# A change to a kernel

A Trainium2 kernel in Tile for eight cores. Each change is traced through the code before it is run; then its result is given, and at the end why.

## The inputs

From the reference program:

~~~python
D_MODEL = 1024
BATCH = 1
SEQ = 1024
DEPTH = 1
HG_HEADS = 8
HG_EXPAND = 128
HG_KEY_DIM = HG_HEADS * HG_EXPAND
HG_VAL_DIM = D_MODEL
HG_HEAD_V = HG_VAL_DIM // HG_HEADS
HG_CHUNK = 64
ATT_Q_HEADS = 16
ATT_KV_HEADS = 4
ATT_HEAD_DIM = 64
ATT_GROUP = ATT_Q_HEADS // ATT_KV_HEADS
ATT_WIDTH = ATT_Q_HEADS * ATT_HEAD_DIM
KV_WIDTH = ATT_KV_HEADS * ATT_HEAD_DIM
WINDOW = 128
ATT_BLOCK = WINDOW
EPS = 1e-6
IN_SIZES = [
    HG_KEY_DIM,
    HG_KEY_DIM,
    HG_VAL_DIM,
    HG_VAL_DIM,
    ATT_WIDTH,
    KV_WIDTH,
    KV_WIDTH,
    ATT_WIDTH,
    D_MODEL,
    D_MODEL,
]
D_IN = sum(IN_SIZES)
SPLIT_POINTS = [int(s) for s in np.cumsum(IN_SIZES)[:-1]]
kernel_name = "hybrid_hgrn2_swa_sink_gated_block"
_drawn_inputs = setup_float32
def setup_float32(seed: int = 0) -> dict:
    key = jax.random.key(0)
    ks = jax.random.split(key, 12)
    f32 = jnp.float32
    return {
        "x": jax.random.normal(ks[0], (BATCH, SEQ, D_MODEL), f32),
        "norm_w": 1.0 + 0.02 * jax.random.normal(ks[1], (DEPTH, D_MODEL), f32),
        "w_in": jax.random.normal(ks[2], (DEPTH, D_MODEL, D_IN), f32) * D_MODEL ** -0.5,
        "hgrn_lower_bound": 0.1 * jax.random.normal(ks[3], (DEPTH + 1, HG_KEY_DIM), f32),
        "hgrn_norm_w": 1.0 + 0.02 * jax.random.normal(ks[4], (DEPTH, HG_VAL_DIM), f32),
        "w_branch_hgrn": jax.random.normal(ks[5], (DEPTH, HG_VAL_DIM, D_MODEL), f32) * HG_VAL_DIM ** -0.5,
        "attn_sinks": 0.5 * jax.random.normal(ks[6], (DEPTH, ATT_Q_HEADS), f32),
        "w_branch_attn": jax.random.normal(ks[7], (DEPTH, ATT_WIDTH, D_MODEL), f32) * ATT_WIDTH ** -0.5,
        "w_out": jax.random.normal(ks[8], (DEPTH, D_MODEL, D_MODEL), f32) * D_MODEL ** -0.5,
        "final_norm_w": 1.0 + 0.02 * jax.random.normal(ks[9], (D_MODEL,), f32),
    }
def setup_float32(seed=0):
    import zlib
    import numpy as np
    out = dict(_drawn_inputs(seed))
    spreads = {}
    factors = {'norm_w': 5.613,
     'hgrn_lower_bound': 8.0,
     'hgrn_norm_w': 28.027,
     'attn_sinks': 64.0,
     'final_norm_w': 8.117}
    for name, (base, spread) in spreads.items():
        noise = np.random.default_rng([zlib.crc32(name.encode()), seed]).standard_normal(out[name].shape)
        drawn = base * np.exp(spread * noise) if base else spread * noise
        out[name] = __import__('jax').numpy.asarray(drawn.astype(out[name].dtype))
    for name, factor in factors.items():
        out[name] = (out[name] * factor).astype(out[name].dtype)
    return out
def setup_inputs():
    return {k: jnp.asarray(v).astype(jnp.bfloat16) for k, v in setup_float32(0).items()}
~~~

## The kernel

This version passes the check below. Parts that the changes do not touch are left out, as marked.

~~~python
from contextlib import ExitStack
import numpy as np
import ml_dtypes
import concourse.bass as bass
from concourse import mybir
from concourse.kernels.custom_comms.mesh import tile_mesh_alltoall_device
from concourse.libnrt import PhysicalAddress, get_dma_mask_from_physical, logical_to_physical_core_id
BF = mybir.dt.bfloat16
F32 = mybir.dt.float32
U8 = mybir.dt.uint8
AF = mybir.ActivationFunctionType
ALU = mybir.AluOpType
AX = mybir.AxisListType
GROUPS = [list(range(8))]
ALL = ("core_a", "core_b", "hbm")
EPS = 1e-6
F_MIN = 2.0 ** -62
PE, ACT, DVE, POOL = "PE", "ACT", "DVE", "POOL"
HOP = 0.2
TABLE = 1.28
class Planner:
    def __init__(self, slots):
        self.free = {PE: 0.0, ACT: 0.0, DVE: 0.0, POOL: 0.0}
        self.slots = {k: [0.0] * v for k, v in slots.items()}
        self.done = {}
        self.chains = []
        self.table = "S"
    def add(self, prio, gen):
        self.chains.append([prio, gen, 0.0, None])
    def event(self, name, at):
        self.done[name] = at
    def start(self, head, ready):
        t = max(self.free[head["eng"]], ready) if "eng" in head else ready
        for n in head.get("need", ()):
            if n not in self.done:
                return None
            t = max(t, self.done[n])
        if "alloc" in head:
            if len(self.slots[head["alloc"]]) < head.get("count", 1):
                return None
            t = max(t, sorted(self.slots[head["alloc"]])[head.get("count", 1) - 1])
        tab = head.get("table")
        if tab and self.table not in tab:
            t += TABLE
        return t
    def run(self):
        for c in self.chains:
            c[3] = next(c[1], None)
        while True:
            best = None
            for c in self.chains:
                if c[3] is None:
                    continue
                t = self.start(c[3], c[2])
                if t is not None:
                    key = (round(t / 0.15), c[0], t)
                    if best is None or key < best[0]:
                        best = (key, c, t)
            if best is None:
                left = [c[3] for c in self.chains if c[3] is not None]
                assert not left, left
                return
            _, c, t = best
            head = c[3]
            if "alloc" in head:
                sl = self.slots[head["alloc"]]
                for _ in range(head.get("count", 1)):
                    sl.remove(min(sl))
            tab = head.get("table")
            if tab and self.table not in tab:
                self.table = tab[0]
            c[3] = next(c[1], None)
            end = t + head["cost"]
            if "eng" in head:
                self.free[head["eng"]] = end
            after = end + head.get("lag", HOP)
            if not head.get("loose"):
                c[2] = after
            if "free" in head:
                self.slots[head["free"]].extend([after] * head.get("count_free", 1))
            if "set" in head:
                self.done[head["set"]] = after
def step(eng, cost, **kw):
    return dict(eng=eng, cost=cost, **kw)
HQ, HF, HI, HG, AQ, AK, AV, AG, MH, MA = 0, 1024, 2048, 3072, 4096, 5120, 5376, 5632, 6656, 7680
def input_shard_spec():
    return {
        "hgrn_lower_bound": (None, ALL),
        "hgrn_norm_w": (None, ALL),
        "attn_sinks": (None, ALL),
    }
def block_masks():
    t = np.arange(32)[None, :]
    s = np.arange(128)[:, None] % 32
    out = []
    for L in (16, 8, 4):
        out.append((t // (2 * L) == s // (2 * L)) & ((t // L) % 2 == 1) & ((s // L) % 2 == 0))
    out.append((t // 4 == s // 4) & (s <= t))
    return np.stack(out, 1).astype(np.uint8)
def kernel(tc, ins, outs):
# ... lines 101 to 105 left out
    c_masks = nc.inline_tensor(block_masks().reshape(128, 128), name="c_masks")
    half = np.arange(128) % 64
    c_pairs = nc.inline_tensor(((half[:, None] == half[None, :]) / 1024.0).astype(np.float32), name="c_pairs")
    tri = np.tril(np.ones((128, 128)))
    c_tri8 = nc.inline_tensor(tri.astype(np.uint8), name="c_tri8")
    c_tritb = nc.inline_tensor(tri.T.astype(ml_dtypes.bfloat16), name="c_tritb")
    with (
        tc.sbuf_pool(name="sb", bufs=1) as sb,
        tc.sbuf_pool(name="wk", bufs=2) as wk,
        tc.psum_pool(name="ps", bufs=1) as ps,
    ):
        def mm_tile(name):
            return ps.tile([128, 512], F32, name=name, tag="mm", bufs=3)
        def ax_tile(name, dt=F32):
            return ps.tile([128, 512 if dt == F32 else 1024], dt, name=name, tag="ax", bufs=3)
        def at_tile(name, dt=F32):
            return ps.tile([128, 512 if dt == F32 else 1024], dt, name=name, tag="at", bufs=2)
        plan = Planner({"mm": 3, "ax": 3, "at": 2})
        nc.scalar.preload_act_table(AF.Sigmoid)
        xin = sb.tile([128, 8, 1024], BF, name="xin", tag="xin")
        clock = [1.15]
        def arrives(name, us):
            clock[0] += us
            plan.event(name, clock[0] + 1.0)
        def load_x(i):
            nc.sync.dma_start(xin[:, i, :], x[i * 128:(i + 1) * 128, :])
            arrives(f"x{i}", 0.78)
        wts = {}
        def load_w(nm, base):
            t = sb.tile([128, 8, 128], BF, name="w_" + nm)
            nc.sync.dma_start(t[:], w[:, bass.ds(pid * 128 + base, 128)].rearrange("(k p) c -> p k c", p=128))
            wts[nm] = t
            arrives("w_" + nm, 1.46)
        def load_c(nm, src, shape, dt, us=0.1, **kw):
            t = sb.tile(shape, dt, name=nm)
            nc.sync.dma_start(t[:], src, **kw)
            arrives(nm, us)
            return t
        load_x(0)
        idbf = load_c("idbf", c_idbf[:, :], [128, 128], BF, 0.18)
        nw8 = load_c("nw8", ins["norm_w"][0].rearrange("(k p) -> k p", p=128), [8, 128], BF, 0.01)
        load_x(1)
        pid = nc.sync.partition_id()
        load_w("hi", HI)
        load_x(2)
        load_x(3)
        load_w("hf", HF)
        load_x(4)
        lbt = load_c("lbt", ins["hgrn_lower_bound"][:, :], [2, 128], BF, 0.01)
        hnw1 = load_c("hnw1", ins["hgrn_norm_w"][:, :], [1, 128], BF, 0.01)
        load_x(5)
        load_x(6)
        load_x(7)
        wkv = sb.tile([128, 8, 128], BF, name="wkv")
        wts["kv"] = wkv
        kvo = (pid // 2) * 64
        nc.sync.dma_start(wkv[:, :, 0:64], w[:, bass.ds(kvo + AK, 64)].rearrange("(k p) c -> p k c", p=128))
        nc.sync.dma_start(wkv[:, :, 64:128], w[:, bass.ds(kvo + AV, 64)].rearrange("(k p) c -> p k c", p=128))
        arrives("w_kv", 1.46)
        load_w("aq", AQ)
        tri8 = load_c("tri8", c_tri8[:, :], [128, 128], U8)
        snk = load_c("snk", ins["attn_sinks"][0:1, :].to_broadcast([128, 2]), [128, 2], BF)
        load_w("hq", HQ)
        masks = sb.tile([128, 4, 32], U8, name="masks")
        nc.sync.dma_start(masks[:].rearrange("p a b -> p (a b)"), c_masks[:, :])
        tritb = load_c("tritb", c_tritb[:, :], [128, 128], BF, 0.3)
        load_w("ag", AG)
        load_w("hg", HG)
        load_w("mh", MH)
        load_w("ma", MA)
        wba = sb.tile([128, 8, 1024], BF, name="wba", tag="xin")
        wbh = sb.tile([128, 8, 1024], BF, name="wbh")
        wo = sb.tile([128, 8, 1024], BF, name="wo")
        xown = sb.tile([64, 2, 1024], BF, name="xown")
        id2 = sb.tile([64, 64], BF, name="id2")
        epst = sb.tile([128, 1], F32, name="epst")
        nc.gpsimd.memset(epst[:], EPS)
        fwh = sb.tile([128, 512], BF, name="fwh")
        fwb = sb.tile([128, 512], BF, name="fwb")
        pairs = sb.tile([128, 128], F32, name="pairs")
        def late_loads():
            nc.sync.dma_start(wba[:], ins["w_branch_attn"][0].rearrange("(k p) c -> p k c", p=128))
            nc.sync.dma_start(wbh[:], ins["w_branch_hgrn"][0].rearrange("(k p) c -> p k c", p=128))
            nc.sync.dma_start(wo[:], ins["w_out"][0].rearrange("(k p) c -> p k c", p=128))
            for h in range(2):
                nc.sync.dma_start(xown[:, h, :], x[bass.ds(pid * 64 + h * 512, 64), :])
            for c in range(2):
                nc.sync.dma_start(fwb[c * 64:(c + 1) * 64, :], ins["final_norm_w"][c * 512:(c + 1) * 512].unsqueeze(0).to_broadcast([64, 512]))
            nc.sync.dma_start(pairs[:], c_pairs[:, :])
        def tail_prep():
            yield step(DVE, 0.5, need=["cin0"], set="prep")
            nc.vector.tensor_scalar(fwh[:], fwb[:], 0.5, None, op0=ALU.mult)
            nc.vector.tensor_scalar(id2[:], idbf[0:64, 0:64], 2.0, None, op0=ALU.mult)
            yield step(ACT, 1.28, need=["gin", "oa0", "oa1", "on0", "on1"], set="sqrt")
            nc.scalar.preload_act_table(AF.Sqrt)
        mhalf = sb.tile([128, 8], F32, name="mhalf")
        nc.gpsimd.memset(mhalf[:], -0.5)
        St = sb.tile([128, 8, 128], BF, name="St")
        nc.gpsimd.memset(St[:], 0.0)
        S0 = sb.tile([128, 256], BF, name="S0")
        nc.gpsimd.memset(S0[:], 0.0)
        va = sb.tile([128, 9, 64], BF, name="va")
        nc.gpsimd.memset(va[:, 0, :], 0.0)
        nwx = sb.tile([128, 8, 128], BF, name="nwx")
        lb = sb.tile([128, 2], F32, name="lb")
        lbs = sb.tile([128, 2], F32, name="lbs")
        dlb = sb.tile([128, 1], F32, name="dlb")
        hnh = sb.tile([128, 1], F32, name="hnh")
        nsink = sb.tile([128, 2], F32, name="nsink")
        psink = sb.tile([128, 2], F32, name="psink")
        nc.gpsimd.tensor_scalar(nsink[:], snk[:], -1.0, None, op0=ALU.mult)
        nc.gpsimd.tensor_scalar(psink[:], snk[:], 1.0, None, op0=ALU.mult)
        def norm_weight():
            yield step(PE, 0.03, need=["nw8", "idbf"], alloc="ax")
            pc = ax_tile("pc", BF)
            nc.tensor.transpose(pc[:, 0:8], nw8[:], idbf[0:8, 0:8])
            yield step(DVE, 1.1, free="ax", set="nwx")
            nc.vector.tensor_copy(nwx[:], pc[:, 0:8].unsqueeze(2).to_broadcast([128, 8, 128]))
        def small():
            yield step(PE, 0.1, need=["lbt", "hnw1", "idbf"], alloc="ax")
            pc2 = ax_tile("pc2", BF)
            nc.tensor.transpose(pc2[:, 0:2], lbt[:], idbf[0:2, 0:2])
            nc.tensor.transpose(pc2[:, 2:3], hnw1[:], idbf[0:1, 0:1])
            yield step(DVE, 0.2, free="ax")
            nc.vector.tensor_copy(lbs[:], pc2[:, 0:2])
            nc.vector.tensor_sub(dlb[:], lbs[:, 0:1], lbs[:, 1:2])
            nc.vector.tensor_scalar(hnh[:], pc2[:, 2:3], 0.5, None, op0=ALU.mult)
            yield step(ACT, 0.2, table="S", set="lb")
            nc.scalar.activation(lb[:, 0:1], dlb[:], AF.Sigmoid)
            nc.scalar.activation(lb[:, 1:2], dlb[:], AF.Sigmoid, scale=-1.0)
        xnT = sb.tile([128, 8, 1024], BF, name="xnT", tag="xnT")
        def x_tile(i):
            yield step(ACT, 1.04, need=[f"x{i}"])
            sq = wk.tile([128, 1024], BF, name="sq", bufs=1)
            ss = wk.tile([128, 1], F32, name="ss", bufs=4)
            nc.scalar.activation(sq[:], xin[:, i, :], AF.Square, accum_out=ss[:])
            yield step(POOL, 0.8)
            ms = wk.tile([128, 1], F32, name="ms", bufs=1)
            nc.gpsimd.tensor_scalar(ms[:], ss[:], 1.0 / 1024, EPS, op0=ALU.mult, op1=ALU.add)
            rs = wk.tile([128, 1], F32, name="rs", bufs=4)
            nc.gpsimd.tensor_tensor(rs[:], ms[:], mhalf[:, 0:1], op=ALU.pow)
            yield step(DVE, 0.4)
            xs = wk.tile([128, 1024], BF, name="xs", tag="tmp", bufs=3)
            nc.vector.tensor_scalar(xs[:], xin[:, i, :], rs[:], None, op0=ALU.mult)
            tag = ("ax", "at")[i % 2]
            yield step(PE, 0.6, alloc=tag, need=["idbf"])
            pt = (ax_tile, at_tile)[i % 2]("pt", BF)
            for k in range(8):
                nc.tensor.transpose(pt[:, k * 128:(k + 1) * 128], xs[:, k * 128:(k + 1) * 128], idbf[:])
            yield step(DVE, 0.6, free=tag, set=f"xn{i}", need=["nwx"])
            nc.vector.tensor_mul(xnT[:, :, i * 128:(i + 1) * 128], pt[:].rearrange("p (k t) -> p k t", k=8), nwx[:])
        HS = [slice(0, 512), slice(512, 1024)]
        XN = [[f"xn{i}" for i in range(4)], [f"xn{i}" for i in range(4, 8)]]
        def proj(nm, half, box):
            wt = wts[nm]
            for k in range(0, 8, 2):
                if k == 0:
                    yield step(PE, 0.53, alloc="mm", need=XN[half] + ["w_" + nm], lag=0)
                    box.append(mm_tile("pj"))
                else:
                    yield step(PE, 0.53, lag=0 if k < 6 else HOP)
                for kk_ in (k, k + 1):
                    nc.tensor.matmul(box[0][:], wt[:, kk_, :], xnT[:, kk_, HS[half]], start=(kk_ == 0), stop=(kk_ == 7))
        def silu2(nm, half, dst, ev):
            box = []
            yield from proj(nm, half, box)
            p = box[0]
            yield step(ACT, 0.48, table="ES")
            th = wk.tile([128, 512], BF, name="th", bufs=3)
            nc.scalar.activation(th[:], p[:], AF.Tanh, scale=0.5)
            yield step(DVE, 0.6, free="mm", set=ev)
            nc.vector.scalar_tensor_tensor(dst, th[:], 1.0, p[:], op0=ALU.add, op1=ALU.mult)
        gl = sb.tile([128, 1024], F32, name="gl")
        kk = sb.tile([128, 1024], BF, name="kk")
        qq = sb.tile([128, 1024], BF, name="qq")
        u = sb.tile([128, 1024], F32, name="u", tag="u")
        def hf_half(h):
            box = []
            yield from proj("hf", h, box)
            p = box[0]
            yield step(ACT, 0.48, table="S", free="mm")
            sg = wk.tile([128, 512], F32, name="sg", tag="tmp", bufs=3)
            nc.scalar.activation(sg[:], p[:], AF.Sigmoid)
            yield step(DVE, 0.4, need=["lb"], set=f"u{h}")
            nc.vector.tensor_scalar(u[:, HS[h]], sg[:], F_MIN, lb[:, 1:2], op0=ALU.max, op1=ALU.mult)
            yield step(DVE, 0.4, set=f"kk{h}")
            nc.vector.tensor_scalar(kk[:, HS[h]], u[:, HS[h]], -1.0, lb[:, 1:2], op0=ALU.mult, op1=ALU.add)
        def log_f():
            for h in range(2):
                yield step(ACT, 0.61, need=["u0", "u1"], table="L", set=f"g{h}", lag=0.1)
                nc.scalar.activation(gl[:, HS[h]], u[:, HS[h]], AF.Ln, bias=lb[:, 0:1])
        vv = sb.tile([128, 8, 128], BF, name="vv")
        def hi_half(h):
            for j in range(4):
                i = h * 4 + j
                if j == 0:
                    yield step(PE, 0.53, alloc="mm", need=[f"xn{i}", "w_hi"], lag=0)
                    p = mm_tile("p_hi")
                else:
                    yield step(PE, 0.53, need=[f"xn{i}"], lag=0 if j < 3 else HOP)
                for k in range(8):
                    nc.tensor.matmul(p[:, j * 128:(j + 1) * 128], xnT[:, k, i * 128:(i + 1) * 128], wts["hi"][:, k, :], start=(k == 0), stop=(k == 7))
            yield step(ACT, 0.48, free="mm", set=f"vv{h}")
            nc.scalar.activation(vv[:, h * 4:(h + 1) * 4, :].rearrange("p a b -> p (a b)"), p[:], AF.Copy)
        kT = sb.tile([128, 1024], BF, name="kT")
        vT = sb.tile([128, 1024], BF, name="vT")
        qT = sb.tile([128, 1024], BF, name="qT")
        def kv_half(h):
            box = []
            yield from proj("kv", h, box)
            p = box[0]
            yield step(DVE, 0.6, set=f"kT{h}", lag=2.6, loose=1)
            nc.vector.tensor_copy(kT[0:64, HS[h]], p[0:64, :])
            nc.sync.dma_start(kT[64:128, HS[h]], kT[0:64, HS[h]])
            if h == 1:
                late_loads()
            yield step(ACT, 0.48, free="mm", set=f"vT{h}")
            nc.scalar.activation(vT[64:128, HS[h]], p[64:128, :], AF.Copy)
        def aq_half(h):
            box = []
            yield from proj("aq", h, box)
            yield step(ACT, 0.48, free="mm", set=f"qT{h}")
            nc.scalar.activation(qT[:, HS[h]], box[0][:], AF.Copy)
        bsb = []
        keep = sb.tile([128, 512], BF, name="keep")
        nc.gpsimd.memset(keep[:], 1.0)
        nc.gpsimd.memset(keep[:, 0:512:128], 0.0)
        E = sb.tile([128, 9, 1024], BF, name="E", tag="E")
        M = E
        kTok = sb.tile([128, 8, 128], BF, name="kTok")
        Sf = [sb.tile([128, 128], F32, name=f"Sf{c}") for c in range(8)]
        Sb = sb.tile([128, 8, 128], BF, name="Sb")
        on = sb.tile([128, 8, 128], BF, name="on")
        hss = sb.tile([128, 8], F32, name="hss")
        hrs = sb.tile([128, 8], F32, name="hrs")
        def par(ap, o, L):
            return ap.rearrange("p (n two l) -> p n two l", two=2, l=L)[:, :, o, :]
        def decays(h):
            yield step(DVE, 1.1, need=[f"g{h}", "kk0", "kk1"], set=f"b{h}")
            if h == 0:
                bsb.append(sb.tile([128, 1024], F32, name="bs", tag="u"))
            bs = bsb[0]
            nc.vector.tensor_tensor_scan(bs[:, HS[h]], keep[:], gl[:, HS[h]], 0.0, op0=ALU.mult, op1=ALU.add)
        def exps(h, eng, lo, levels):
            e = nc.gpsimd if eng == POOL else nc.vector
            hs = HS[h]
            cost = 1.2 if eng == POOL else 0.66
            for i, L in enumerate(levels):
                yield step(eng, cost, need=[f"b{h}"], lag=0 if i == 0 else HOP)
                if i == 0:
                    d = wk.tile([128, 2, 512], F32, name="d", tag="tmp", bufs=3)
                b = bsb[0][:, hs]
                if L == 128:
                    bv = b.rearrange("p (n l) -> p n l", l=128)
                    e.tensor_sub(d[:, i, :].rearrange("p (n l) -> p n l", l=128), bv[:, :, 127:128].to_broadcast([128, 4, 128]), bv)
                else:
                    mid = b.rearrange("p (n l) -> p n l", l=2 * L)[:, :, L - 1:L].to_broadcast([128, 256 // L, L])
                    e.tensor_sub(par(d[:, i, :], 0, L), mid, par(b, 0, L))
                    e.tensor_sub(par(d[:, i, :], 1, L), par(b, 1, L), mid)
            yield step(ACT, 1.04, table="E", set=f"E{lo}{h}")
            nc.scalar.activation(E[:, lo:lo + 2, hs], d[:], AF.Exp)
        def exps_direct(h):
            yield step(ACT, 0.61, table="E", need=[f"b{h}"], set=f"E0{h}", lag=0.1)
            nc.scalar.activation(E[:, 0, HS[h]], bsb[0][:, HS[h]], AF.Exp)
        def exps_base(h):
            hs = HS[h]
            yield step(POOL, 1.0, need=[f"b{h}"])
            d = wk.tile([128, 512], F32, name="d", tag="tmp", bufs=3)
            bv = bsb[0][:, hs].rearrange("p (n l) -> p n l", l=4)
            nc.gpsimd.tensor_sub(d[:].rearrange("p (n l) -> p n l", l=4), bv, bv[:, :, 1:2].to_broadcast([128, 128, 4]))
            yield step(ACT, 1.23, table="E", set=f"E7{h}")
            nc.scalar.activation(E[:, 7, hs], d[:], AF.Exp)
            nc.scalar.activation(E[:, 8, hs], d[:], AF.Exp, scale=-1.0)
        def states(h):
            hs = HS[h]
            cb = slice(h * 4, h * 4 + 4)
            yield step(DVE, 0.34, need=[f"E1{h}", f"kk{h}"])
            nc.vector.tensor_mul(M[:, 1, hs], E[:, 1, hs], kk[:, hs])
            yield step(PE, 0.26, alloc="ax")
            pk = ax_tile("pk", BF)
            for j in range(4):
                c = h * 4 + j
                nc.tensor.transpose(pk[:, j * 128:(j + 1) * 128], M[:, 1, c * 128:(c + 1) * 128], idbf[:])
            yield step(ACT, 0.48, free="ax")
            nc.scalar.activation(kTok[:, cb, :].rearrange("p a b -> p (a b)"), pk[:, 0:512], AF.Copy)
            yield step(PE, 0.26, alloc="ax", need=[f"vv{h}"])
            pkv = ax_tile("pkv")
            for j in range(4):
                c = h * 4 + j
                if c < 7:
                    nc.tensor.matmul(pkv[:, j * 128:(j + 1) * 128], kTok[:, c, :], vv[:, c, :], start=True, stop=True)
            last = 4 if h == 0 else 3
            for j in range(last):
                c = h * 4 + j
                kvs = pkv[:, j * 128:(j + 1) * 128]
                kw = dict(free="ax") if j == last - 1 else {}
                yield step(DVE, 0.26, set=f"S{c + 1}", need=[f"S{c}", f"E0{h}"] if c else [], **kw)
                if c == 0:
                    nc.vector.tensor_copy(Sf[1][:], kvs)
                else:
                    nc.vector.scalar_tensor_tensor(Sf[c + 1][:], Sf[c][:], E[:, 0, c * 128 + 127:c * 128 + 128], kvs, op0=ALU.mult, op1=ALU.add)
                nc.gpsimd.tensor_copy(Sb[:, c + 1, :], Sf[c + 1][:])
        def products(h):
            hs = HS[h]
            for li, L in enumerate((64, 32, 16, 8, 4)):
                yield step(DVE, 0.4, need=[f"E{(1, 3, 3, 5, 5)[li]}{h}", f"q{h}", f"kk{h}"], set=f"M{li}{h}", loose=1)
                for o, src in ((0, kk), (1, qq)):
                    nc.vector.tensor_mul(par(M[:, 2 + li, hs], o, L), par(E[:, 2 + li, hs], o, L), par(src[:, hs], o, L))
            yield step(DVE, 0.68, need=[f"E7{h}", f"q{h}", f"kk{h}"], set=f"M5{h}", loose=1)
            nc.vector.tensor_mul(M[:, 7, hs], E[:, 7, hs], qq[:, hs])
            nc.vector.tensor_mul(M[:, 8, hs], E[:, 8, hs], kk[:, hs])
            yield step(DVE, 0.34, need=[f"E0{h}", f"q{h}"] + ([f"S{c}" for c in range(1, 5)] if h == 0 else [f"S{c}" for c in range(5, 8)]), set=f"M6{h}", loose=1)
            nc.vector.tensor_mul(M[:, 0, hs], E[:, 0, hs], qq[:, hs])
        def scores(h):
            cb = slice(h * 4, h * 4 + 4)
            chunks = range(h * 4, h * 4 + 4)
            yield step(PE, 0.26, alloc="ax", need=[f"M0{h}"])
            p64 = ax_tile("p64")
            for j, c in enumerate(chunks):
                a = c * 128
                nc.tensor.matmul(p64[0:64, j * 64:(j + 1) * 64], M[:, 2, a:a + 64], M[:, 2, a + 64:a + 128], start=True, stop=True)
            yield step(ACT, 0.26, free="ax", loose=1)
            nc.scalar.activation(St[0:64, cb, 64:128], p64[0:64, 0:256].rearrange("p (c t) -> p c t", c=4), AF.Copy)
            yield step(PE, 0.2, alloc="ax", need=[f"M1{h}"])
            p32 = ax_tile("p32")
            for j, c in enumerate(chunks):
                for o in (0, 64):
                    a = c * 128 + o
                    nc.tensor.matmul(p32[o:o + 32, j * 32:(j + 1) * 32], M[:, 3, a:a + 32], M[:, 3, a + 32:a + 64], start=True, stop=True)
            yield step(ACT, 0.32, free="ax", loose=1)
            for o in (0, 64):
                nc.scalar.activation(St[o:o + 32, cb, o + 32:o + 64], p32[o:o + 32, 0:128].rearrange("p (c t) -> p c t", c=4), AF.Copy)
            s0 = S0[:, h * 128:(h + 1) * 128].rearrange("p (c t) -> p c t", c=4)
            for mi, (lk, lq) in enumerate(((4, 4), (5, 5), (6, 6), (8, 7))):
                kw = dict(alloc="ax") if mi == 0 else {}
                yield step(PE, 0.2, need=[f"M{mi + 2}{h}"], set=f"pd{mi}{h}", loose=1, **kw)
                if mi == 0:
                    pd = ax_tile("pd")
                for j, c in enumerate(chunks):
                    for o in range(4):
                        a = c * 128 + o * 32
                        d = mi * 128 + j * 32
                        nc.tensor.matmul(pd[o * 32:(o + 1) * 32, d:d + 32], M[:, lk, a:a + 32], M[:, lq, a:a + 32], start=True, stop=True, tile_position=(0, o * 32))
            for mi in range(4):
                kw = dict(free="ax") if mi == 3 else {}
                yield step(DVE, 0.2, need=[f"pd{mi}{h}"], **kw)
                nc.vector.copy_predicated(s0, masks[:, mi:mi + 1, :].to_broadcast([128, 4, 32]), pd[:, mi * 128:(mi + 1) * 128].rearrange("p (c t) -> p c t", c=4))
            yield step(DVE, 0.4)
            for o in range(4):
                nc.vector.tensor_copy(St[o * 32:(o + 1) * 32, cb, o * 32:(o + 1) * 32], s0[o * 32:(o + 1) * 32])
            yield step(PE, 0.46, alloc="ax", need=[f"M6{h}", f"vv{h}", f"S{h * 4 + (4 if h == 0 else 3)}"])
            po = ax_tile("po")
            for j, c in enumerate(chunks):
                dst = po[:, j * 128:(j + 1) * 128]
                if c > 0:
                    nc.tensor.matmul(dst, M[:, 0, c * 128:(c + 1) * 128], Sb[:, c, :], start=True, stop=False)
                nc.tensor.matmul(dst, St[:, c, :], vv[:, c, :], start=(c == 0), stop=True)
            yield step(ACT, 1.0)
            for j, c in enumerate(chunks):
                hsq = wk.tile([128, 128], BF, name="hsq")
                nc.scalar.activation(hsq[:], po[:, j * 128:(j + 1) * 128], AF.Square, accum_out=hss[:, c:c + 1])
            yield step(POOL, 1.3)
            hms = wk.tile([128, 4], F32, name="hms")
            nc.gpsimd.tensor_scalar(hms[:], hss[:, cb], 1.0 / 128, 4 * EPS, op0=ALU.mult, op1=ALU.add)
            nc.gpsimd.tensor_tensor(hrs[:, cb], hms[:], mhalf[:, 0:4], op=ALU.pow)
            yield step(DVE, 0.6, free="ax", set=f"on{h}")
            nc.vector.tensor_mul(on[:, cb, :], po[:].rearrange("p (a b) -> p a b", a=4), hrs[:, cb].unsqueeze(2).to_broadcast([128, 4, 128]))
        vd = sb.tile([128, 8, 64], BF, name="vd")
        negm = sb.tile([128, 16], F32, name="negm")
        den = sb.tile([128, 16], F32, name="den")
        es = sb.tile([128, 16], F32, name="es")
        rden = sb.tile([128, 16], F32, name="rden")
        P = sb.tile([128, 16, 128], BF, name="P")
        PT = sb.tile([128, 16, 128], BF, name="PT")
        PTd = sb.tile([128, 16, 128], BF, name="PTd")
        oa = sb.tile([128, 8, 128], BF, name="oa")
        n16 = negm[:].rearrange("p (n h) -> p n h", h=2)
        def values(b):
            yield step(PE, 0.13, alloc="at", need=[f"vT{b}"])
            pv = at_tile("pv", BF)
            for j in range(4):
                n = b * 4 + j
                nc.tensor.transpose(pv[:, j * 64:(j + 1) * 64], vT[64:128, n * 128:(n + 1) * 128], idbf[64:128, 64:128])
            yield step(DVE, 0.2, free="at")
            nc.vector.tensor_copy(va[:, b * 4 + 1:b * 4 + 5, :], pv[:, 0:256].rearrange("p (a b) -> p a b", a=4))
            yield step(DVE, 0.2, set=f"vd{b}")
            nc.vector.tensor_sub(vd[:, b * 4:b * 4 + 4, :], va[:, b * 4 + 1:b * 4 + 5, :], va[:, b * 4:b * 4 + 4, :])
        def probs(b, n2, h):
            yield step(PE, 0.3, alloc="at", need=["qT%d" % b, "kT%d" % b, "tri8"])
            pa = at_tile("pa")
            pav = pa[:].rearrange("p (n s k) -> p n s k", n=2, s=2)
            for j in range(2):
                n = n2 * 2 + j
                lhs = qT[h * 64:(h + 1) * 64, n * 128:(n + 1) * 128]
                if n == 0:
                    nc.tensor.matmul(pa[:, 128:256], lhs, kT[h * 64:(h + 1) * 64, 0:128], start=True, stop=True)
                else:
                    nc.tensor.matmul(pa[:, j * 256:(j + 1) * 256], lhs, kT[h * 64:(h + 1) * 64, (n - 1) * 128:(n + 1) * 128], start=True, stop=True)
            yield step(DVE, 0.34)
            if n2 == 0:
                nc.vector.memset(pa[:, 0:128], -1e30)
            nc.vector.copy_predicated(pav[:, :, 0, :], tri8[:].unsqueeze(1).to_broadcast([128, 2, 128]), pav[:, :, 1, :])
            yield step(DVE, 0.33)
            nm = n16[:, n2 * 2:n2 * 2 + 2, h]
            rmax = wk.tile([128, 2], F32, name="rmax")
            nc.vector.tensor_reduce(rmax[:], pav[:, :, 0, :], axis=AX.X, op=ALU.max, negate=True)
            yield step(DVE, 0.13)
            nc.vector.tensor_scalar(nm, rmax[:], 0.125, nsink[:, h:h + 1], op0=ALU.mult, op1=ALU.min)
            yield step(ACT, 0.7, table="E", free="at", set=f"P{b}{n2}{h}")
            for j in range(2):
                i = (n2 * 2 + j) * 2 + h
                nc.scalar.activation(P[:, i, :], pav[:, j, 0, :], AF.Exp, bias=negm[:, i:i + 1], scale=0.125, accum_out=den[:, i:i + 1])
        def mixed(b):
            i8 = slice(b * 8, b * 8 + 8)
            yield step(ACT, 0.38, table="E", need=[f"P{b}{n2}{h}" for n2 in (b * 2, b * 2 + 1) for h in range(2)], set=f"es{b}", loose=1)
            for h in range(2):
                nc.scalar.activation(es[:, i8].rearrange("p (n h) -> p n h", h=2)[:, :, h], n16[:, b * 4:b * 4 + 4, h], AF.Exp, bias=psink[:, h:h + 1])
            yield step(PE, 0.53, alloc="at", need=[f"P{b}{n2}{h}" for n2 in (b * 2, b * 2 + 1) for h in range(2)])
            pp = at_tile("pp", BF)
            for i in range(8):
                nc.tensor.transpose(pp[:, i * 128:(i + 1) * 128], P[:, b * 8 + i, :], idbf[:])
            ppv = pp[:].rearrange("p (a q) -> p a q", a=8)
            yield step(ACT, 0.9, loose=1, set=f"PT{b}")
            nc.scalar.activation(PT[:, i8, :], ppv, AF.Copy)
            yield step(DVE, 0.6, set=f"PTd{b}", loose=1)
            nc.vector.tensor_mul(PTd[:, i8, :], ppv, tritb[:].unsqueeze(1).to_broadcast([128, 8, 128]))
            yield step(DVE, 0.25, need=[f"es{b}", f"PT{b}"], free="at", loose=1)
            nc.vector.tensor_add(den[:, i8], den[:, i8], es[:, i8])
            nc.vector.reciprocal(rden[:, i8], den[:, i8])
            yield step(PE, 0.53, alloc="at", need=[f"PT{b}", f"PTd{b}", f"vd{b}"])
            po = at_tile("poa")
            for i in range(8):
                n = b * 4 + i // 2
                dst = po[:, i * 64:(i + 1) * 64]
                nc.tensor.matmul(dst, PT[:, b * 8 + i, :], va[:, n, :], start=True, stop=False)
                nc.tensor.matmul(dst, PTd[:, b * 8 + i, :], vd[:, n, :], start=False, stop=True)
            yield step(DVE, 0.6, free="at", set=f"oa{b}")
            nc.vector.tensor_mul(oa[:, b * 4:b * 4 + 4, :].rearrange("p a (h d) -> p (a h) d", h=2), po[:].rearrange("p (a d) -> p a d", a=8), rden[:, i8].unsqueeze(2).to_broadcast([128, 8, 64]))
        Gh = sb.tile([128, 1024], BF, name="Gh")
        Ga = sb.tile([128, 1024], BF, name="Ga")
        cat = sb.tile([128, 2, 8, 2, 64], BF, name="cat")
        cin = sb.tile([128, 2, 8, 128], BF, name="cin")
        gates = sb.tile([128, 8, 2, 2, 64], BF, name="gates")
        gin = sb.tile([128, 8, 256], BF, name="gin")
        gv = gin[:].rearrange("p a (h b t) -> p a h b t", h=2, b=2)
        def gate(src, G, scal, b, h, ev):
            yield step(PE, 0.26, alloc="at", need=ev)
            pq = at_tile("pq", BF)
            for j in range(4):
                nc.tensor.transpose(pq[:, j * 128:(j + 1) * 128], src[:, h * 4 + j, :], idbf[:])
            yield step(DVE, 0.66, free="at", set=f"cat{b}{h}")
            nc.vector.scalar_tensor_tensor(cat[:, h, :, b, :], pq[:, 0:512].rearrange("p (r t) -> p r t", r=8), scal, G[:, HS[h]].rearrange("p (r t) -> p r t", r=8), op0=ALU.mult, op1=ALU.mult)
        def send(h):
            yield step(POOL, 0.1, need=[f"cat0{h}", f"cat1{h}"], set=f"cin{h}", lag=3.0)
            tile_mesh_alltoall_device(tc, cin[:, h], cat[:, h].rearrange("p r b t -> p r (b t)"), replica_groups=GROUPS)
        def mix(gi, nm, h):
            box = []
            yield from proj(nm, h, box)
            yield step(ACT, 0.48, table="ES", free="mm", set=f"mix{gi}{h}")
            nc.scalar.activation(gates[:, :, h, gi, :], box[0][:].rearrange("p (r t) -> p r t", r=8), AF.Tanh, scale=0.5)
        def send_gates():
            yield step(POOL, 0.1, need=[f"mix{gi}{h}" for gi in range(2) for h in range(2)], set="gin", lag=4.0)
            tile_mesh_alltoall_device(tc, gin[:], gates[:].rearrange("p r h b t -> p r (h b t)"), replica_groups=GROUPS)
        ybox = []
        gather = ExitStack()
        def tail(h):
            mg = None
            for q in range(2):
                qs = slice(q * 4, q * 4 + 4)
                ms = []
                for b, wt, gi in ((0, wba, 1), (1, wbh, 0)):
                    for c in range(q * 4, q * 4 + 4):
                        kw = dict(alloc="mm", count=2, need=[f"cin{h}"]) if (q, b, c) == (0, 0, 0) else {}
                        yield step(PE, 0.27, lag=0, **kw)
                        if kw:
                            py = [mm_tile("py") for _ in range(2)]
                            mg = wk.tile([128, 8, 64], BF, name="mg")
                        for k in range(8):
                            nc.tensor.matmul(py[b][:, c * 64:(c + 1) * 64], wt[:, k, c * 128:(c + 1) * 128], cin[:, h, k, b * 64:(b + 1) * 64], start=(k == 0), stop=(k == 7))
                    kw = dict(free="mm") if q == 1 else {}
                    yield step(DVE, 0.35, need=["gin"], loose=1, **kw)
                    m = wk.tile([128, 4, 64], BF, name=f"m{gi}")
                    nc.vector.scalar_tensor_tensor(m[:], gv[:, qs, h, gi, :], 1.0, py[b][:, q * 256:(q + 1) * 256].rearrange("p (a t) -> p a t", a=4), op0=ALU.add, op1=ALU.mult)
                    ms.append(m)
                yield step(DVE, 0.2, loose=1, set=f"mg{q}{h}")
                nc.vector.tensor_add(mg[:, qs, :], ms[0][:], ms[1][:])
            for k in range(8):
                kw = dict(alloc="mm", need=["prep", f"mg0{h}"]) if k == 0 else dict(need=[f"mg{k // 4}{h}"])
                yield step(PE, 0.25, lag=0 if k < 7 else HOP, **kw)
                if k == 0:
                    pw = mm_tile("pw")
                    for c in range(2):
                        nc.tensor.matmul(pw[c * 64:(c + 1) * 64, :], id2[:], xown[:, h, c * 512:(c + 1) * 512], start=True, stop=False, tile_position=(0, c * 64))
                for c in range(2):
                    nc.tensor.matmul(pw[c * 64:(c + 1) * 64, :], mg[:, k, :], wo[:, k, c * 512:(c + 1) * 512], start=False, stop=(k == 7), tile_position=(0, c * 64))
            yield step(ACT, 0.6, set=f"ss{h}", need=["sqrt"], loose=1)
            ysq = wk.tile([128, 512], BF, name="ysq", tag="sq", bufs=1)
            yss = wk.tile([128, 1], F32, name="yss")
            nc.scalar.activation(ysq[:], pw[:], AF.Square, scale=0.5, accum_out=yss[:])
            yield step(DVE, 0.6, loose=1, free="mm")
            yw = wk.tile([128, 512], BF, name="yw")
# ... lines 607 to 611 left out
            ysd = wk.tile([128, 1], F32, name="ysd")
            nc.scalar.activation(ysd[:], pn[:, 0:1], AF.Sqrt, bias=epst[:])
            yield step(DVE, 0.07, lag=0.1)
            yrs = wk.tile([128, 1], F32, name="yrs")
            nc.vector.reciprocal(yrs[:], ysd[:])
            yield step(DVE, 0.26)
            yo = wk.tile([128, 512], BF, name="yo")
            nc.vector.tensor_scalar(yo[:], yw[:], yrs[:], None, op0=ALU.mult)
            yield step(POOL, 0.1)
            if h == 0:
                ybox.extend(sb.tile([128, 8, 512], BF, name=f"yall{a}", tag=("xnT", "E")[a]) for a in range(2))
# ... lines 623 to 625 left out
            E_ = mybir.EngineType
            arrived = cc.sems[h]
            if True:
                for arm in tc.SwitchCoreId([E_.Pool, E_.SP]):
                    rank = arm.logical % 8
                    def phys(r):
                        return logical_to_physical_core_id(arm.logical - rank + r, arm.node_id_4)
                    if rank:
                        dst = PhysicalAddress.from_phys(phys(0), node_id=arm.node_id_4)
                        cc.remote_dma(yall[:, rank, :], yo[:], remote_sem=arrived, pid=dst.pnc, routing_id=dst.rid,
                                      dma_engine_mask=get_dma_mask_from_physical(arm.pa.phys, dst.phys))
                    else:
                        if h == 0:
                            cc.wait_entry_barrier(synchronizes=[yall[:]])
                        total = sum(get_dma_mask_from_physical(phys(r), arm.pa.phys).bit_count() for r in range(1, 8))
                        for c in range(2):
                            nc.sync.dma_start(oh[:, 0, c * 512:(c + 1) * 512], yo[c * 64:(c + 1) * 64, :])
                        cc.wait_inc(arrived, total, acquire=[yall[:]])
                        for c in range(2):
                            nc.sync.dma_start(oh[:, 1:8, c * 512:(c + 1) * 512], yall[c * 64:(c + 1) * 64, 1:8, :])
        order = [norm_weight(), small()]
        order += [x_tile(i) for i in range(8)]
        order += [hf_half(0), hf_half(1), log_f(), hi_half(0), hi_half(1)]
        order += [decays(0), kv_half(0), aq_half(0), silu2("hq", 0, qq[:, HS[0]], "q0")]
        for h in range(2):
            if h == 1:
                order += [decays(1), kv_half(1), aq_half(1), silu2("hq", 1, qq[:, HS[1]], "q1")]
            order += [exps(h, DVE, 1, (128, 64)), exps_direct(h), exps(h, POOL, 3, (32, 16)), exps(h, DVE, 5, (8, 4)), exps_base(h)]
            order += [states(h), values(h)]
            order += [probs(h, n2, a) for n2 in (h * 2, h * 2 + 1) for a in range(2)]
            order += [products(h), scores(h), mixed(h)]
        for h in range(2):
            order += [silu2("ag", h, Ga[:, HS[h]], f"ga{h}"), silu2("hg", h, Gh[:, HS[h]], f"gh{h}")]
            order += [gate(oa, Ga, 0.5, 0, h, [f"oa{h}", f"ga{h}"]), gate(on, Gh, hnh[:], 1, h, [f"on{h}", f"gh{h}"]), send(h)]
            if h == 0:
                order += [mix(gi, nm, a) for gi, nm in enumerate(("mh", "ma")) for a in range(2)]
                order += [send_gates()]
        order += [tail_prep(), tail(0), tail(1)]
        for i, g in enumerate(order):
            plan.add(i, g)
        E_ = mybir.EngineType
        with tc.manual_schedule(engines={E_.PE, E_.Activation, E_.DVE, E_.SP}):
            plan.run()
            gather.close()
~~~

## The check

Each version is built for the chip and then run in the instruction-level simulator with its race detector on. The run must end, and the outputs must be finite and agree with the reference within bounds. A version can fail by a data race, a semaphore race, a deadlock, NaN or inf, wrong values, a read of memory that it has not written, or a refusal by the build. The simulator fills memory that was never written with NaN and refuses most reads of bytes that still belong to an earlier tile. Tile gives a tile its slot at its first write; tiles of one tag take their slots in the order in which the code first writes them, while other ready work may be reordered; a deadlock over slots is found when the kernel is built. The race detector takes semaphore waits and drains, with what follows from them, as order. Queue order serves between TensorE's matmuls and transposes, except in the row-tile case below; on another engine it does not order a compute instruction's write after an earlier compute instruction's read, whatever the distance. It also counts as data races, when nothing orders them, two engines on one PSUM bank and 32-partition quadrant, reads included; two matmuls from different row tiles of one tiling mode into one bank and quadrant; and two Pool instructions in which different Q7 cores both read or both write the same 16 partitions, the cores being counted from each operand's start partition. A wait on an engine's compute instruction covers its earlier compute instructions. Most reads of SBUF or PSUM bytes last written under another tensor's name are refused, padding included.

## Change 1, to the kernel above

~~~diff
--- before.py
+++ after.py
@@ -17,6 +17,7 @@
 F_MIN = 2.0 ** -62
 PE, ACT, DVE, POOL = "PE", "ACT", "DVE", "POOL"
 HOP = 0.2
+PAD = 0.3
 TABLE = 1.28
 class Planner:
     def __init__(self, slots):
@@ -30,15 +31,17 @@
     def event(self, name, at):
         self.done[name] = at
     def start(self, head, ready):
-        t = max(self.free[head["eng"]], ready) if "eng" in head else ready
+        pad = PAD if head["eng"] == PE else 0.0
+        t = max(self.free[head["eng"]], ready + (pad if head.get("pad") else 0.0))
         for n in head.get("need", ()):
             if n not in self.done:
                 return None
-            t = max(t, self.done[n])
-        if "alloc" in head:
-            if len(self.slots[head["alloc"]]) < head.get("count", 1):
+            t = max(t, self.done[n] + pad)
+        tags = head.get("alloc", "").split()
+        for tag in tags:
+            if len(self.slots[tag]) < tags.count(tag):
                 return None
-            t = max(t, sorted(self.slots[head["alloc"]])[head.get("count", 1) - 1])
+            t = max(t, sorted(self.slots[tag])[tags.count(tag) - 1] + pad)
         tab = head.get("table")
         if tab and self.table not in tab:
             t += TABLE
@@ -62,22 +65,21 @@
                 return
             _, c, t = best
             head = c[3]
-            if "alloc" in head:
-                sl = self.slots[head["alloc"]]
-                for _ in range(head.get("count", 1)):
-                    sl.remove(min(sl))
+            for tag in head.get("alloc", "").split():
+                self.slots[tag].remove(min(self.slots[tag]))
             tab = head.get("table")
             if tab and self.table not in tab:
                 self.table = tab[0]
             c[3] = next(c[1], None)
+            if c[3] is not None and head["eng"] != PE and not head.get("loose"):
+                c[3]["pad"] = True
             end = t + head["cost"]
-            if "eng" in head:
-                self.free[head["eng"]] = end
+            self.free[head["eng"]] = end
             after = end + head.get("lag", HOP)
             if not head.get("loose"):
                 c[2] = after
-            if "free" in head:
-                self.slots[head["free"]].extend([after] * head.get("count_free", 1))
+            for tag in head.get("free", "").split():
+                self.slots[tag].append(after)
             if "set" in head:
                 self.done[head["set"]] = after
 def step(eng, cost, **kw):
@@ -120,7 +122,12 @@
             return ps.tile([128, 512 if dt == F32 else 1024], dt, name=name, tag="ax", bufs=3)
         def at_tile(name, dt=F32):
             return ps.tile([128, 512 if dt == F32 else 1024], dt, name=name, tag="at", bufs=2)
-        plan = Planner({"mm": 3, "ax": 3, "at": 2})
+        warm = sb.tile([128, 512], BF, name="warm", tag="tmpw")
+        nc.vector.memset(warm[:], 0.0)
+        for i in range(7):
+            wp = mm_tile("wp")
+            nc.tensor.matmul(wp[:], warm[:, 0:128], warm[:], start=True, stop=True)
+        plan = Planner({"mm": 3, "ax": 3, "at": 2, "tmp": 3})
         nc.scalar.preload_act_table(AF.Sigmoid)
         xin = sb.tile([128, 8, 1024], BF, name="xin", tag="xin")
         clock = [1.15]
@@ -141,21 +148,29 @@
             nc.sync.dma_start(t[:], src, **kw)
             arrives(nm, us)
             return t
+        def load_half_w(nm, base, part):
+            if part == 0:
+                wts[nm] = sb.tile([128, 8, 128], BF, name="w_" + nm)
+            ks = slice(part * 4, part * 4 + 4)
+            nc.sync.dma_start(wts[nm][:, ks, :], w[part * 512:(part + 1) * 512, bass.ds(pid * 128 + base, 128)].rearrange("(k p) c -> p k c", p=128))
+            arrives("w_" + nm, 0.73)
         load_x(0)
         idbf = load_c("idbf", c_idbf[:, :], [128, 128], BF, 0.18)
         nw8 = load_c("nw8", ins["norm_w"][0].rearrange("(k p) -> k p", p=128), [8, 128], BF, 0.01)
         load_x(1)
         pid = nc.sync.partition_id()
-        load_w("hi", HI)
         load_x(2)
+        load_half_w("hi", HI, 0)
         load_x(3)
-        load_w("hf", HF)
         load_x(4)
+        load_half_w("hi", HI, 1)
+        load_x(5)
+        load_x(6)
+        load_half_w("hf", HF, 0)
+        load_x(7)
+        load_half_w("hf", HF, 1)
         lbt = load_c("lbt", ins["hgrn_lower_bound"][:, :], [2, 128], BF, 0.01)
         hnw1 = load_c("hnw1", ins["hgrn_norm_w"][:, :], [1, 128], BF, 0.01)
-        load_x(5)
-        load_x(6)
-        load_x(7)
         wkv = sb.tile([128, 8, 128], BF, name="wkv")
         wts["kv"] = wkv
         kvo = (pid // 2) * 64
@@ -181,7 +196,7 @@
         epst = sb.tile([128, 1], F32, name="epst")
         nc.gpsimd.memset(epst[:], EPS)
         fwh = sb.tile([128, 512], BF, name="fwh")
-        fwb = sb.tile([128, 512], BF, name="fwb")
+        fwb = sb.tile([128, 512], BF, name="fwb", tag="tmpw")
         pairs = sb.tile([128, 128], F32, name="pairs")
         def late_loads():
             nc.sync.dma_start(wba[:], ins["w_branch_attn"][0].rearrange("(k p) c -> p k c", p=128))
@@ -244,11 +259,11 @@
             nc.gpsimd.tensor_scalar(ms[:], ss[:], 1.0 / 1024, EPS, op0=ALU.mult, op1=ALU.add)
             rs = wk.tile([128, 1], F32, name="rs", bufs=4)
             nc.gpsimd.tensor_tensor(rs[:], ms[:], mhalf[:, 0:1], op=ALU.pow)
-            yield step(DVE, 0.4)
+            yield step(DVE, 0.4, alloc="tmp")
             xs = wk.tile([128, 1024], BF, name="xs", tag="tmp", bufs=3)
             nc.vector.tensor_scalar(xs[:], xin[:, i, :], rs[:], None, op0=ALU.mult)
             tag = ("ax", "at")[i % 2]
-            yield step(PE, 0.6, alloc=tag, need=["idbf"])
+            yield step(PE, 0.5, alloc=tag, free="tmp", need=["idbf"])
             pt = (ax_tile, at_tile)[i % 2]("pt", BF)
             for k in range(8):
                 nc.tensor.transpose(pt[:, k * 128:(k + 1) * 128], xs[:, k * 128:(k + 1) * 128], idbf[:])
@@ -266,12 +281,23 @@
                     yield step(PE, 0.53, lag=0 if k < 6 else HOP)
                 for kk_ in (k, k + 1):
                     nc.tensor.matmul(box[0][:], wt[:, kk_, :], xnT[:, kk_, HS[half]], start=(kk_ == 0), stop=(kk_ == 7))
+        def silu2_pool(nm, half, dst, ev):
+            box = []
+            yield from proj(nm, half, box)
+            yield step(ACT, 0.96, table="ES", free="mm")
+            th = wk.tile([128, 512], BF, name="th", bufs=2)
+            pc = wk.tile([128, 512], BF, name="pc", bufs=2)
+            nc.scalar.activation(th[:], box[0][:], AF.Tanh, scale=0.5)
+            nc.scalar.activation(pc[:], box[0][:], AF.Copy)
+            yield step(POOL, 1.4, set=ev)
+            nc.gpsimd.tensor_mul(th[:], th[:], pc[:])
+            nc.gpsimd.tensor_add(dst, th[:], pc[:])
         def silu2(nm, half, dst, ev):
             box = []
             yield from proj(nm, half, box)
             p = box[0]
             yield step(ACT, 0.48, table="ES")
-            th = wk.tile([128, 512], BF, name="th", bufs=3)
+            th = wk.tile([128, 512], BF, name="th", bufs=2)
             nc.scalar.activation(th[:], p[:], AF.Tanh, scale=0.5)
             yield step(DVE, 0.6, free="mm", set=ev)
             nc.vector.scalar_tensor_tensor(dst, th[:], 1.0, p[:], op0=ALU.add, op1=ALU.mult)
@@ -283,10 +309,10 @@
             box = []
             yield from proj("hf", h, box)
             p = box[0]
-            yield step(ACT, 0.48, table="S", free="mm")
+            yield step(ACT, 0.48, table="S", free="mm", alloc="tmp")
             sg = wk.tile([128, 512], F32, name="sg", tag="tmp", bufs=3)
             nc.scalar.activation(sg[:], p[:], AF.Sigmoid)
-            yield step(DVE, 0.4, need=["lb"], set=f"u{h}")
+            yield step(DVE, 0.4, need=["lb"], set=f"u{h}", free="tmp")
             nc.vector.tensor_scalar(u[:, HS[h]], sg[:], F_MIN, lb[:, 1:2], op0=ALU.max, op1=ALU.mult)
             yield step(DVE, 0.4, set=f"kk{h}")
             nc.vector.tensor_scalar(kk[:, HS[h]], u[:, HS[h]], -1.0, lb[:, 1:2], op0=ALU.mult, op1=ALU.add)
@@ -314,8 +340,8 @@
             box = []
             yield from proj("kv", h, box)
             p = box[0]
-            yield step(DVE, 0.6, set=f"kT{h}", lag=2.6, loose=1)
-            nc.vector.tensor_copy(kT[0:64, HS[h]], p[0:64, :])
+            yield step(ACT, 0.48, set=f"kT{h}", lag=2.6, loose=1)
+            nc.scalar.activation(kT[0:64, HS[h]], p[0:64, :], AF.Copy)
             nc.sync.dma_start(kT[64:128, HS[h]], kT[0:64, HS[h]])
             if h == 1:
                 late_loads()
@@ -351,7 +377,7 @@
             hs = HS[h]
             cost = 1.2 if eng == POOL else 0.66
             for i, L in enumerate(levels):
-                yield step(eng, cost, need=[f"b{h}"], lag=0 if i == 0 else HOP)
+                yield step(eng, cost, need=[f"b{h}"], lag=0 if i == 0 else HOP, alloc="tmp" if i == 0 else "")
                 if i == 0:
                     d = wk.tile([128, 2, 512], F32, name="d", tag="tmp", bufs=3)
                 b = bsb[0][:, hs]
@@ -362,18 +388,18 @@
                     mid = b.rearrange("p (n l) -> p n l", l=2 * L)[:, :, L - 1:L].to_broadcast([128, 256 // L, L])
                     e.tensor_sub(par(d[:, i, :], 0, L), mid, par(b, 0, L))
                     e.tensor_sub(par(d[:, i, :], 1, L), par(b, 1, L), mid)
-            yield step(ACT, 1.04, table="E", set=f"E{lo}{h}")
+            yield step(ACT, 1.04, table="E", set=f"E{lo}{h}", free="tmp")
             nc.scalar.activation(E[:, lo:lo + 2, hs], d[:], AF.Exp)
         def exps_direct(h):
             yield step(ACT, 0.61, table="E", need=[f"b{h}"], set=f"E0{h}", lag=0.1)
             nc.scalar.activation(E[:, 0, HS[h]], bsb[0][:, HS[h]], AF.Exp)
         def exps_base(h):
             hs = HS[h]
-            yield step(POOL, 1.0, need=[f"b{h}"])
+            yield step(POOL, 1.0, need=[f"b{h}"], alloc="tmp")
             d = wk.tile([128, 512], F32, name="d", tag="tmp", bufs=3)
             bv = bsb[0][:, hs].rearrange("p (n l) -> p n l", l=4)
             nc.gpsimd.tensor_sub(d[:].rearrange("p (n l) -> p n l", l=4), bv, bv[:, :, 1:2].to_broadcast([128, 128, 4]))
-            yield step(ACT, 1.23, table="E", set=f"E7{h}")
+            yield step(ACT, 1.23, table="E", set=f"E7{h}", free="tmp")
             nc.scalar.activation(E[:, 7, hs], d[:], AF.Exp)
             nc.scalar.activation(E[:, 8, hs], d[:], AF.Exp, scale=-1.0)
         def states(h):
@@ -575,7 +601,7 @@
                 ms = []
                 for b, wt, gi in ((0, wba, 1), (1, wbh, 0)):
                     for c in range(q * 4, q * 4 + 4):
-                        kw = dict(alloc="mm", count=2, need=[f"cin{h}"]) if (q, b, c) == (0, 0, 0) else {}
+                        kw = dict(alloc="mm mm", need=[f"cin{h}"]) if (q, b, c) == (0, 0, 0) else {}
                         yield step(PE, 0.27, lag=0, **kw)
                         if kw:
                             py = [mm_tile("py") for _ in range(2)]
@@ -650,12 +676,12 @@
         for h in range(2):
             if h == 1:
                 order += [decays(1), kv_half(1), aq_half(1), silu2("hq", 1, qq[:, HS[1]], "q1")]
-            order += [exps(h, DVE, 1, (128, 64)), exps_direct(h), exps(h, POOL, 3, (32, 16)), exps(h, DVE, 5, (8, 4)), exps_base(h)]
+            order += [exps(h, DVE, 1, (128, 64)), exps_direct(h), exps(h, POOL, 3, (32, 16)), exps(h, (DVE, POOL)[h], 5, (8, 4)), exps_base(h)]
             order += [states(h), values(h)]
             order += [probs(h, n2, a) for n2 in (h * 2, h * 2 + 1) for a in range(2)]
             order += [products(h), scores(h), mixed(h)]
         for h in range(2):
-            order += [silu2("ag", h, Ga[:, HS[h]], f"ga{h}"), silu2("hg", h, Gh[:, HS[h]], f"gh{h}")]
+            order += [silu2_pool("ag", h, Ga[:, HS[h]], f"ga{h}"), silu2_pool("hg", h, Gh[:, HS[h]], f"gh{h}")]
             order += [gate(oa, Ga, 0.5, 0, h, [f"oa{h}", f"ga{h}"]), gate(on, Gh, hnh[:], 1, h, [f"on{h}", f"gh{h}"]), send(h)]
             if h == 0:
                 order += [mix(gi, nm, a) for gi, nm in enumerate(("mh", "ma")) for a in range(2)]
~~~

### Trace

1. Hunks in order.
 - `PAD`; `start`, `run`: multi-tag `alloc`/`free` strings, a PE pad, `head["eng"]` required.
 - `warm` (SBUF tag `tmpw`), seven `wp` tiles in tag `mm`, planner tag `tmp` with 3 slots.
 - `load_half_w`; `w_hi` and `w_hf` loaded in halves, and the loads reordered.
 - `fwb` moved to tag `tmpw`.
 - `x_tile`, `hf_half`, `exps`, `exps_base`: `tmp` accounting.
 - `silu2_pool` with new `pc`; `th` from 3 to 2 buffers.
 - `kT` evacuated on ACT instead of DVE.
 - `tail`: `alloc="mm mm"`.
 - Half 1's `exps(…, 5, (8, 4))` on Pool; the `ag`/`hg` gates through `silu2_pool`.

2. Planner mechanics. Every printed `step` names an engine, so `head["eng"]` resolves. `alloc=""` splits to an empty list, so the second trip of `exps` claims nothing. For `"mm mm"`, `tags.count` is 2, the second-smallest time is taken, and the loop removes two slots. The tail returns them with `free="mm"` at q=1 for b=0 and b=1. `pw` claims one and returns one at the `yw` step. Balance holds on the printed lines; tail is partly left out.

3. Can `tmp` accounting stop the planner at `assert not left`? `x_tile` claims at DVE and returns at PE; `hf_half` claims at ACT and returns at DVE; `exps` and `exps_base` claim at the first subtraction and return at ACT. Worst hold: both `hf_half` chains hold two slots awaiting `lb`. `small` needs only `ax` and loaded constants, not `tmp`; one slot remains for x tiles. An x tile holding `tmp` waits for `ax` or `at`, which earlier tiles return once `nwx` is set. `norm_weight` needs one `ax` slot and is ready as soon as the early `nw8` arrives, when at most x0 competes. No cycle. An allocation is emitted only after the releasing step has been emitted, so real slot waits point backwards.

4. Warm-up. `nc.vector.memset(warm[:], 0.0)` writes all 128×512 bf16 before any matmul reads it. Each `wp[:]` is 512 fp32, one 2 KiB bank, with `start=True`. Three slots serve seven tiles: the fourth follows the first's release, and both are TensorE writes in queue order. The banks then pass to `pj`/`p_hi`, whose first matmuls also start groups. Each reader reads its own tile after matmuls write all its columns. Unread `wp` data harms nothing.

5. `fwb` shares `warm`'s slot. Its first writes are the two DMAs in `late_loads`, partitions 0–63 and 64–127, all 512 columns. They must follow the seven matmul reads of `warm`, which depend only on the memset and, for their slots, on earlier warm-up matmuls. `fwh` reads `fwb` at `tail_prep`, after both writes, so no bytes remain under the name `warm`.

6. Half loads. `pid` is assigned before the first `load_half_w`. Part 0 fills k=0..3 from rows 0–511, part 1 k=4..7 from rows 512–1023; rearranged shape [128,4,128] matches. `arrives` records the event twice, the later time overwriting the earlier, before the plan runs. Even a wrong estimate changes only order: a matmul on `wts["hi"][:, 7, :]` still depends on the second DMA. `lbt` and `hnw1` remain before `small`.

7. `kT` on ACT: `nc.scalar.activation(kT[0:64, HS[h]], p[0:64, :], AF.Copy)` reads PSUM and writes SBUF, legal for ScalarE. The DMA to rows 64–127 reads what ACT wrote, a tracked dependency. The `vT` copy is now on the same engine, removing a two-engine bank access.

8. `silu2_pool`. ACT reads PSUM twice and writes `th` and `pc`, both [128,512] bf16 in SBUF. Pool then computes `th*pc` and adds `pc` into `dst`; no Pool operand is in PSUM, which the Trainium skill's PSUM page forbids. All operands start at partition 0, so each core handles the same 16 partitions throughout. The second Pool operation reads `th` as rewritten by the first, under tracked dependencies. The value is p·tanh(p/2)+p, the old expression with extra bf16 roundings of a few thousandths of |p|.

9. Do two `th` buffers deadlock? The planner does not model `th`. Formerly a `th` lived inside an `mm` claim, so three sufficed; in the pool version `mm` returns at ACT. Users in sequence: hq0, hq1, then ag/hg. hq0's DVE step stands ahead of half 0's exps in priority, so it should be emitted soon after its ACT step. hq1 can linger behind half 0 DVE work, occupying one slot. Then hg0's ACT waits for ag0's slot. That release needs two Pool operations, whose inputs are earlier ACT writes, and Pool is absent from the `manual_schedule` engine set, so they may go around unready Pool work. `pc` behaves likewise. A DVE-held cycle needs hq0 and hq1 both unread when ag0's ACT is emitted; a projection costs 2.1 µs on PE, making that unlikely though not excluded by a line.

10. Half 1's levels 8 and 4 on Pool: `mid` is [128, 256//L, L], i.e. [128,32,8] and [128,64,4], matching `par(...)`. `bs` and `d` are SBUF fp32. The Exp waits for both subtractions. Writing `E[:, 5:7]` precedes `products` as before.

11. Space is near the limit. The printed `sb` tags sum to about 184,464 bytes: weights and wide tiles dominate, with `fwb` and `warm` counted once. `wk`: sq 2048, tmp 12288, th 2048, pc 2048, mg 2048, m0/m1 2048, yw and yo 4096, hsq 512, and about 108 for small tiles: 27,244. Total 211,708 against about 208 KiB (about 212,800). Rounding small tiles to 32 bytes adds about 700, leaving roughly 400 bytes. The change's net growth is 1 KiB (pc +2, th −1, warm shared). It fits on the printed lines; the left-out tail lines could add only an unseen amount.

12. Weighing. No data race, unwritten read or illegal operand appears. The riskiest new access is `th` with two buffers; Pool's independent consumption closes the gate chains, and hq0's early DVE step closes the rest with good likelihood. The next risk is the thin SBUF margin. The forecast is a pass.

Verdict before the run: it passes the check (chance of passing: 77 in 100).

### Result

The version passed the check.

## Why change 1 passed

A near version deadlocked:

~~~text
concourse.bass_interp.DeadlockException: Deadlock detected!
Tile d_649 (needed by I-650, InstTensorTensor from kernel.py::387) is waiting for a slot of tag 'tmp' of pool 'wk' (bufs=3); all of that tag's slots are held by d_564, d_597, d_634.
Tile pv_791 (needed by I-792, InstMatmult from kernel.py::515) is waiting for a slot of tag 'at' of pool 'ps' (bufs=2); all of that tag's slots are held by pa_652, pa_667.
If the tiles on a line above must be live at the same time, raise bufs= for their tag or give some of them another tag.
Core 0, ins I-655, InstTensorCopy from kernel.py::431 deadlocked waiting for instruction I-650, InstTensorTensor from kernel.py::387 to start in instruction I-655
[cut]
~~~

From that version to this one (the hunks that bear on the fault; 6 others are left out):

~~~diff
--- before.py
+++ after.py
@@ -129,5 +128,5 @@
             wp = mm_tile("wp")
             nc.tensor.matmul(wp[:], warm[:, 0:128], warm[:], start=True, stop=True)
-        plan = Planner({"mm": 3, "ax": 3, "at": 2})
+        plan = Planner({"mm": 3, "ax": 3, "at": 2, "tmp": 3})
         nc.scalar.preload_act_table(AF.Sigmoid)
         xin = sb.tile([128, 8, 1024], BF, name="xin", tag="xin")
@@ -379,5 +378,5 @@
             cost = 1.2 if eng == POOL else 0.66
             for i, L in enumerate(levels):
-                yield step(eng, cost, need=[f"b{h}"], lag=0 if i == 0 else HOP)
+                yield step(eng, cost, need=[f"b{h}"], lag=0 if i == 0 else HOP, alloc="tmp" if i == 0 else "")
                 if i == 0:
                     d = wk.tile([128, 2, 512], F32, name="d", tag="tmp", bufs=3)
@@ -390,5 +389,5 @@
                     e.tensor_sub(par(d[:, i, :], 0, L), mid, par(b, 0, L))
                     e.tensor_sub(par(d[:, i, :], 1, L), par(b, 1, L), mid)
-            yield step(ACT, 1.04, table="E", set=f"E{lo}{h}")
+            yield step(ACT, 1.04, table="E", set=f"E{lo}{h}", free="tmp")
             nc.scalar.activation(E[:, lo:lo + 2, hs], d[:], AF.Exp)
         def exps_direct(h):
@@ -397,9 +396,9 @@
         def exps_base(h):
             hs = HS[h]
-            yield step(POOL, 1.0, need=[f"b{h}"])
+            yield step(POOL, 1.0, need=[f"b{h}"], alloc="tmp")
             d = wk.tile([128, 512], F32, name="d", tag="tmp", bufs=3)
             bv = bsb[0][:, hs].rearrange("p (n l) -> p n l", l=4)
             nc.gpsimd.tensor_sub(d[:].rearrange("p (n l) -> p n l", l=4), bv, bv[:, :, 1:2].to_broadcast([128, 128, 4]))
-            yield step(ACT, 1.23, table="E", set=f"E7{h}")
+            yield step(ACT, 1.23, table="E", set=f"E7{h}", free="tmp")
             nc.scalar.activation(E[:, 7, hs], d[:], AF.Exp)
             nc.scalar.activation(E[:, 8, hs], d[:], AF.Exp, scale=-1.0)
~~~

The change lets half 1's `exps(h, (DVE, POOL)[h], 5, (8, 4))` run on Pool and re-times the plan, so the three `tmp` slots (`bufs=3`) are the weak place. PE, ACT, DVE and SP follow the printed plan order. A `d` tile takes its slot at the first `tensor_sub` and gives it back only after the `AF.Exp` activation on ACT.

The near version's planner knew `mm`, `ax` and `at` but not `tmp`. It could place a fourth subtraction before the Exp that releases an older `d`. The message shows the tag full: `d_649` waits while `d_564`, `d_597` and `d_634` hold all three slots. I-655, a TensorCopy, waits for I-650 to start, and `pv_791` waits for `at` slots held by `pa_652` and `pa_667`. Likely an Exp stands on ACT behind work that needs DVE instructions queued after I-650; the message does not print that link.

The passing version adds `"tmp": 3`, `alloc="tmp"` on the subtraction and `free="tmp"` on the Exp step. A claim beyond the third is then emitted only once a releasing step has been emitted. The rule, that a tile waits for a slot of its tag, comes from the message and the check.

The first kernel also had no `tmp` count; the order its costs and arrivals produced protected it.

On a chip. No chip run of this version is shown, and a pass in the simulator leaves that open.

The trace in hindsight. The forecast was right. Step 3 decided it: it balanced every `tmp` claim and return and found that an allocation is emitted only after its releasing step, which the near version's deadlock confirms as the real risk. Recounted, step 11's 184,464, 27,244 and 211,708 bytes hold against about 212,800, and the build settles the space doubt including the left-out lines. Steps 9 and 12 rested partly on a guess ("unlikely though not excluded by a line", "good likelihood") about when the `hq` reads are planned; the pass settles that two `th` buffers suffice in this order. Step 12 ranked `th` as riskiest, although the near run points to `tmp`. Steps 2 and 11 touched the left-out tail and said so.

To carry over. When a hand-written planner fixes the queue order and a change moves or re-times work, check for every tag shared by several chains either that it is claimed and returned in the planner, with the return on or after the step that last reads the tile, or that its buffers suffice in the new order, as for `th` here.
